# A change to a kernel

A Trainium2 kernel in raw Bass for eight cores. Each change is traced through the code before it is run; then its result is given, and at the end why.

## The inputs

From the reference program:

~~~python
D_MODEL = 1024
BATCH = 1
SEQ = 512
DEPTH = 1
N_META = 16
CHUNK = 64
PAD = CHUNK - N_META
M_HEADS = 4
R_HEADS = 4
HEAD_DIM = D_MODEL // (M_HEADS + R_HEADS)
M_WIDTH = M_HEADS * HEAD_DIM
R_WIDTH = R_HEADS * HEAD_DIM
MIX_WIDTH = M_WIDTH + R_WIDTH
PROJ_WIDTH = 4 * M_WIDTH + 4 * R_WIDTH + 2 * M_HEADS
PEER_HEADS = 8
PEER_KEYS = 128
PEER_EXPERTS = PEER_KEYS * PEER_KEYS
PEER_TOPK = 16
PEER_QDIM = 256
PEER_TOKEN_BLOCK = 256
ROPE_BASE = 10000.0
EPS = 1e-6
kernel_name = "hymba_mlstm_retnet_peer_block"
F32 = jnp.float32
_drawn_inputs = setup_inputs
def setup_inputs(seed: int = 0) -> dict:
    key = jax.random.key(seed)
    ks = jax.random.split(key, 16)
    nrm = jax.random.normal
    x = nrm(ks[0], (BATCH, SEQ, D_MODEL), F32)
    meta_tokens = nrm(ks[1], (N_META, D_MODEL), F32)
    norm1_w = 1.0 + 0.01 * nrm(ks[2], (DEPTH, D_MODEL), F32)
    w_in = nrm(ks[3], (DEPTH, D_MODEL, PROJ_WIDTH), F32) * D_MODEL ** -0.5
    i_bias = 0.1 * nrm(ks[4], (DEPTH, M_HEADS), F32)
    f_bias = jnp.linspace(3.0, 6.0, M_HEADS, dtype=F32)[None, :] + 0.01 * nrm(ks[5], (DEPTH, M_HEADS), F32)
    gate_bias = jnp.concatenate([i_bias, f_bias], axis=-1)
    m_norm_w = 1.0 + 0.01 * nrm(ks[6], (DEPTH, M_WIDTH), F32)
    r_norm_w = 1.0 + 0.01 * nrm(ks[7], (DEPTH, R_WIDTH), F32)
    w_out = nrm(ks[8], (DEPTH, MIX_WIDTH, D_MODEL), F32) * MIX_WIDTH ** -0.5
    norm2_w = 1.0 + 0.01 * nrm(ks[9], (DEPTH, D_MODEL), F32)
    peer_w_query = nrm(ks[10], (DEPTH, D_MODEL, PEER_HEADS * PEER_QDIM), F32) * D_MODEL ** -0.5
    peer_sub_keys = nrm(ks[11], (DEPTH, 2, PEER_KEYS, PEER_QDIM // 2), F32) * (PEER_QDIM // 2) ** -0.5
    peer_w_down = nrm(ks[12], (DEPTH, PEER_EXPERTS, D_MODEL), F32) * D_MODEL ** -0.5
    peer_w_up = nrm(ks[13], (DEPTH, PEER_EXPERTS, D_MODEL), F32) * PEER_HEADS ** -0.5
    final_norm_w = 1.0 + 0.01 * nrm(ks[14], (D_MODEL,), F32)
    return {"x": x, "meta_tokens": meta_tokens, "norm1_w": norm1_w, "w_in": w_in,
            "gate_bias": gate_bias, "m_norm_w": m_norm_w, "r_norm_w": r_norm_w, "w_out": w_out,
            "norm2_w": norm2_w, "peer_w_query": peer_w_query, "peer_sub_keys": peer_sub_keys,
            "peer_w_down": peer_w_down, "peer_w_up": peer_w_up, "final_norm_w": final_norm_w}
def setup_inputs(seed=0):
    import zlib
    import numpy as np
    out = dict(_drawn_inputs(seed))
    spreads = {}
    factors = {'m_norm_w': 23.843, 'r_norm_w': 41.726, 'norm2_w': 21.29, 'final_norm_w': 33.123}
    for name, (base, spread) in spreads.items():
        noise = np.random.default_rng([zlib.crc32(name.encode()), seed]).standard_normal(out[name].shape)
        drawn = base * np.exp(spread * noise) if base else spread * noise
        out[name] = __import__('jax').numpy.asarray(drawn.astype(out[name].dtype))
    for name, factor in factors.items():
        out[name] = (out[name] * factor).astype(out[name].dtype)
    return out
~~~

## The kernel

This version passes the check below. Parts that the changes do not touch are left out, as marked.

~~~python
import math
from contextlib import ExitStack
import concourse.bass as bass
from concourse import mybir
F32 = mybir.dt.float32
F32R = mybir.dt.float32r
F16 = mybir.dt.float16
BF16 = mybir.dt.bfloat16
U32 = mybir.dt.uint32
ALU = mybir.AluOpType
ACT = mybir.ActivationFunctionType
AX = mybir.AxisListType
CORES = 8
P = 128
D = 1024
KD = D // P
SEQ = 512
META = 16
PAD = 16
TOK = PAD + META + SEQ
NQ = SEQ // CORES
MH, RH = 4, 4
NH = MH + RH
HQ = MH * NQ
PH = 8
PAIRS = PH // 2
TOPK = 16
TOP8 = 8
NKEY = 128
EPS = 1e-6
SCALE = P ** -0.5
SMALL = 32
ROWS = [SMALL, P, P, P, P]
KT = len(ROWS)
T0 = [sum(ROWS[:t]) for t in range(KT)]
assert T0[-1] + ROWS[-1] == TOK
OWN = slice(TOK - NQ, TOK)
OWN0 = TOK - NQ - T0[-1]
# ... lines 39 to 46 stand in the diff
F_ROW = 32
# ... lines 48 to 58 stand in the diff
B_END = B_PQ + 4 * PAIRS
C_ONE = 0
C_MASK = P
C_IOTA = C_MASK + 2 * NQ
# ... lines 63 to 70 stand in the diff
FINAL = range(FIRST.stop + RING, B_END)
FIRST_SLOT = 14
# ... lines 73 to 79 stand in the diff
    if B_WO <= b < B_PQ:
        return b - NH
# ... lines 82 to 88 stand in the diff
            return scope.enter_context(nc.sbuf_tensor(name, shape, dt))
        def sem(name):
            return ctx.enter_context(nc.semaphore(name))
        def share_place(name, *groups):
            made, most = [], 0
            for group in groups:
                with ExitStack() as region:
                    made += [sb(n, shape, dt, region) for n, shape, dt in group]
                most = max(most, sum(math.prod(shape[1:]) * (2 if dt in (F16, BF16) else 4) for n, shape, dt in group))
            sb(name, [P, -(-most // 4)])
# ... lines 99 to 104 stand in the diff
        sums = sb("sums", [P, 16])
# ... lines 106 to 108 left out
        wk_h, wk_l, gain2, h_res, h_gained, fgain, hg = share_place(
            "wk_place", [("wk_h", [P, 2, D], F32R), ("wk_l", [P, 2, D], F32R)],
            [(n, [P, D // 2], F32) for n in ("gain2", "h_res", "h_gained", "fgain")] + [("hg", [P, D], F32)])
        with ExitStack() as mixer_rows:
            xn_h = sb("xn_h", [P, KT, D], F32R, mixer_rows)
# ... lines 114 to 120 stand in the diff
            with ExitStack() as region:
                krot = sb("krot", [P, 2, TOK], scope=region)
# ... lines 123 to 125 left out
                prob = sb("prob", [P, KT, HQ], scope=region)
                with ExitStack() as inner:
                    g_rows = sb("g_rows", [MH, 4, TOK], scope=inner)
                pm_h = sb("pm_h", [P, KT, HQ], F32R, region)
                pm_l = sb("pm_l", [P, KT, HQ], F32R, region)
        with ExitStack() as region:
            rows = sb("rows", [P, GRING, 2, D], scope=region)
        with ExitStack() as region:
# ... lines 134 to 141 stand in the diff
        topv = sb("topv", [P, 2, TOPK])
        topi = sb("topi", [P, 2, TOPK], U32)
        topf = sb("topf", [P, 2, TOPK], F16)
        tv = sb("tv", [P, TOPK])
        ti = sb("ti", [P, TOPK], U32)
        sel = sb("sel", [P, 2, TOP8])
        tj = sb("tj", [P, 2, TOP8, 2], U32)
        eidx = sb("eidx", [P, PAIRS, TOPK], U32)
        dist = sb("dist", [P, PAIRS, TOPK])
        expd = sb("expd", [P, PAIRS, TOPK])
        den = sb("den", [P, PAIRS, 2])
# ... lines 153 to 160 stand in the diff
        xq = sb("xq", [P, KD, NQ])
        ones_r = sb("ones_r", [P, P], F32R)
        gb = sb("gb", [G_ROWS, 1])
        own_rows = sb("own_rows", [MH, 2, NQ])
        u_col = sb("u_col", [P, KT, MH])
        qT = sb("qT", [P, 2, HQ])
        qrot = sb("qrot", [P, HQ])
        tmp = sb("tmp", [P, 2, HQ])
        floor_bc = sb("floor_bc", [P, HQ])
# ... lines 170 to 175 left out
        ps = ctx.enter_context(nc.psum_tensor("ps", [P, 8, 512], F32))
        x_loaded = [sem(f"x_loaded{t}") for t in range(KT)]
        w_loaded = [sem(f"w_loaded{u}") for u in range(RING)]
        gathered = [sem(f"gathered{s}") for s in range(GRING)]
# ... lines 180 to 185 stand in the diff
        act_step, dve_step = sem("act_step"), sem("dve_step")
        nt_r, nt_xn, nt_tr, nt_hi, nt_lo, own_xn, own_tr, xq_act, xq_dve, xn_hi, xn_split = (sem(n) for n in ("nt_r", "nt_xn", "nt_tr", "nt_hi", "nt_lo", "own_xn", "own_tr", "xq_act", "xq_dve", "xn_hi", "xn_split"))
        wg_hi, wg_lo, g_mm, g_an, g_ln, g_u, g_fl, bc_done = (sem(n) for n in ("wg_hi", "wg_lo", "g_mm", "g_an", "g_ln", "g_u", "g_fl", "bc_done"))
        ones_ready, d_pre, d_exp, d_mask, floor_ready = (sem(n) for n in ("ones_ready", "d_pre", "d_exp", "d_mask", "floor_ready"))
        q_ready, qp_done, qp_hi, qp_lo, rot_ready = (sem(n) for n in ("q_ready", "qp_done", "qp_hi", "qp_lo", "rot_ready"))
        s_done, p_ready, p_hi, p_lo, sr_done, pr_ready, pr_hi, pr_lo = (sem(n) for n in ("s_done", "p_ready", "p_hi", "p_lo", "sr_done", "pr_ready", "pr_hi", "pr_lo"))
        den_done, den_read, den_ready, den_turned, pa_done, pa_ready = (
            sem(n) for n in ("den_done", "den_read", "den_ready", "den_turned", "pa_done", "pa_ready"))
        o_ready, mean_ready, hr_ready, yn_ready, y_tr, y_ready = (
            sem(n) for n in ("o_ready", "mean_ready", "hr_ready", "yn_ready", "y_tr", "y_ready"))
# ... lines 196 to 202 stand in the diff
            sem(n) for n in ("h_squared", "h_summed", "y_squared", "y_summed", "f_r", "f_dve"))
        block = ctx.enter_context(nc.Block())
        def per_head(ap):
            return ap.rearrange("p (h q) -> p h q", q=NQ)
# ... lines 207 to 212 left out
        def tile_cols(t):
            return slice(T0[t], T0[t] + ROWS[t])
# ... lines 215 to 227 left out
        q_rows = hx[:, :, :].rearrange("p g n -> p (g n)")
        def two_tiles(ap, b):
            return ap[:, 2 * b:2 * b + 2, :].rearrange("p k n -> p (k n)")
        @block.sync
        def _(sp):
            def load_block(b):
                n = ring_use(b)
                if n >= RING:
                    before = RINGED[n - RING]
                    if before in B_KR:
                        sp.wait_ge(k_lo, B_KR.index(before) + 1)
                    else:
                        sp.wait_ge(w_used, blocks_used(before))
                sp.dma_start(raw[:, n % RING, :], w_blocks[b, :, :]).then_inc(w_loaded[n % RING], 16)
# ... lines 242 to 267 stand in the diff
            sp.dma_start(gain2[:, :], gain2_in).then_inc(res_loaded, 16)
            sp.dma_start(fgain[:, :], final_gain).then_inc(res_loaded, 16)
# ... lines 270 to 280 left out
            sp.wait_ge(f_dve, 1)
            sp.dma_start(out[:, 0:512], hg[0:NQ, 0:512]).then_inc(stored, 16)
# ... lines 283 to 299 stand in the diff
                if n >= 1:
                    pool.wait_ge(xn_split, n)
                low = xn_h[THIRD_ROWS, t, :] if t == 0 else xn_l[:, t, :]
# ... lines 303 to 317 stand in the diff
                nc.gpsimd.indirect_dma_start(out=rows[:, n % GRING, :, :].rearrange("p a d -> p (a d)"), out_offset=None, in_=w_experts,
                                             in_offset=bass.IndirectOffsetOnAxis(ap=eidx[:, i, k:k + 1], axis=0)
                                             ).then_inc(gathered[n % GRING], 16)
        @block.scalar
        def _(act):
            own = [0]
            def link(ins):
                own[0] += 1
                ins.then_inc(act_step, 1)
                act.wait_ge(act_step, own[0])
# ... lines 328 to 334 left out
            def token_rstd(n):
                t = NORM_OF[n]
                r = ROWS[t]
                act.wait_ge(x_loaded[t], 16)
                link(nc.scalar.activation(junk[0:r, :], xf[0:r, t, :], ACT.Square, accum_out=sums[0:r, t:t + 1]))
                link(nc.scalar.activation(sums[0:r, t:t + 1], sums[0:r, t:t + 1], ACT.Ln, bias=EPS, scale=1.0 / D))
                nc.scalar.activation(rstd[0:r, t:t + 1], sums[0:r, t:t + 1], ACT.Exp, scale=-0.5).then_inc(nt_r, 1)
            def high_rows(n):
                t = NORM_OF[n]
                act.wait_ge(nt_xn, n + 1)
# ... lines 345 to 355 stand in the diff
            high_xt(2)
            token_rstd(4)
            high_xt(3)
# ... lines 359 to 386 stand in the diff
                act.wait_ge(ready, 2)
                for part in (THIRD_ROWS, FIRST_ROWS):
                    ins = nc.scalar.copy(dst[part, 0, :], prob[FIRST_ROWS, 0, :])
                ins.then_inc(done, 1)
# ... lines 391 to 401 left out
            def read_heads(g):
# ... lines 403 to 408 stand in the diff
            high_probs(pr_h, pr_ready, pr_hi)
# ... lines 410 to 476 left out
        def _(dve):
            own = [0]
            def step(ins):
                own[0] += 1
                ins.then_inc(dve_step, 1)
            def behind():
                dve.wait_ge(dve_step, own[0])
            def link(ins):
                step(ins)
                behind()
# ... lines 487 to 491 left out
            def norm_rows(n):
                t = NORM_OF[n]
                r = ROWS[t]
                dve.wait_ge(nt_r, n + 1)
# ... lines 496 to 507 stand in the diff
            low_xt(2)
# ... lines 509 to 538 left out
            nc.vector.tensor_tensor(own_rows[:, 1, :], gf[:, OWN], gt[:, OWN], ALU.add).then_inc(g_u, 1)
# ... lines 540 to 546 stand in the diff
                if h >= 2:
                    dve.wait_ge(sr_done, h - 1)
                def halves(ap):
                    return ap.rearrange("p (c n) -> p c n", c=2)
                src = ps[:, 2 * slot:2 * slot + 2, 0:KHALF]
                for a, b in ((high, low), (low, high)):
# ... lines 553 to 579 stand in the diff
                        ins.then_inc(ready, 1)
            def low_probs(dst_h, dst_l, done_h, done_l):
                dve.wait_ge(done_h, 1)
                nc.vector.tensor_tensor(dst_l[:, BIG, :], prob[:, BIG, :], dst_h[:, BIG, :].bitcast(F32), ALU.subtract).then_inc(done_l, 1)
# ... lines 584 to 598 left out
            def head_outputs(g):
                dve.wait_ge(hr_ready, g + 1)
# ... lines 601 to 619 stand in the diff
            link(nc.vector.reciprocal(og[:, :, :], og[:, :, :]))
# ... lines 621 to 639 left out
            def route(i):
                par = i % 2
                first, second = slice(0, TOP8), slice(TOP8, TOPK)
# ... lines 643 to 669 stand in the diff
                behind()
# ... lines 671 to 684 stand in the diff
                nc.vector.scalar_tensor_tensor(rows[:, n % GRING, 0, :], rows[:, n % GRING, 0, :], 1.0, hg[:, :], ALU.mult, ALU.mult,
# ... lines 686 to 709 left out
        def _(pe):
# ... lines 711 to 714 left out
            def block_of(b):
# ... lines 716 to 722 left out
                if b in FINAL:
                    pe.wait_ge(final_loaded, 16 * len(FINAL))
# ... lines 725 to 732 stand in the diff
                    ins.then_inc(w_used, 1)
            def turn_rows(n):
                t = NORM_OF[n]
                r = ROWS[t]
                pe.wait_ge(*((own_xn, 1) if n == 0 else (nt_xn, n + 1)))
                if n >= 2:
                    pe.wait_ge(nt_lo, n - 1)
                for k in range(KD):
                    if n == 0 and k == KD // 2:
                        ins.then_inc(own_tr, 1)
# ... lines 743 to 752 stand in the diff
                for k in range(KD):
# ... lines 754 to 757 left out
            def retention_keys(h):
                pe.wait_ge(k_lo, h + 1)
                if h >= 2:
                    pe.wait_ge(k_turned, h - 1)
                for c in range(2):
                    cols = slice(c * KHALF, (c + 1) * KHALF)
                    for k in range(KD):
                        w = slice(k * P, (k + 1) * P)
# ... lines 766 to 828 stand in the diff
                for t in range(1, KT):
# ... lines 830 to 860 left out
            def residual(bank):
                for half in range(2):
# ... lines 863 to 872 stand in the diff
            pe.wait_ge(den_ready, 1)
# ... lines 874 to 947 left out
    consts = np.zeros((P, C_END), f32)
    half = P // 2
# ... lines 950 to 953 left out
    ret = np.zeros((P, KT, RH, NQ), f32)
# ... lines 955 to 959 left out
    gate_consts, rope = [], []
# ... lines 961 to 972 left out
        rope.append(np.stack([np.cos(ang), sin], axis=1).astype(f32))
    return consts, ret.reshape(P, KT, HQ), gate_consts, rope
def kernel(x, meta_tokens, norm1_w, w_in, gate_bias, m_norm_w, r_norm_w, w_out, norm2_w,
# ... lines 976 to 990 left out
    mv, rk, rv = (columns(part[n]) for n in (2, 5, 6))
    queries = np.concatenate([part[0], part[4]], axis=1).reshape(KD, P, D)
    out_gates = np.stack([part[3], part[7]]).reshape(2, D, 2, 2, P).transpose(1, 3, 0, 2, 4).reshape(KD, P, D)
    mk_turned = np.asarray(part[1]).T.reshape(MH, P, D)
    pq = np.asarray(peer_w_query)[0].reshape(2, 2, 2, P, 2, PAIRS, 2 * P)
# ... lines 996 to 1010 stand in the diff
# ... lines 1011 to 1023 left out
# ... lines 1024 to 1029 stand in the diff
~~~

## The check

Each version is built for the chip and then run in the instruction-level simulator with its race detector on. The run must end, and the outputs must be finite and agree with the reference within bounds. A version can fail by a data race, a semaphore race, a deadlock, NaN or inf, wrong values, a read of memory that it has not written, or a refusal by the build. The simulator fills memory that was never written with NaN and refuses most reads of bytes that still belong to an earlier tile.

## Change 1, to the kernel above

~~~diff
--- before.py
+++ after.py
@@ -39,8 +39,7 @@
 FIRST_ROWS, SECOND_ROWS, THIRD_ROWS = (slice(n * SMALL, (n + 1) * SMALL) for n in range(3))
 STACK = slice(0, 3 * SMALL)
 BIG = slice(1, KT)
-M_AT = [(6, 0), (0, 0), (0, HQ), (1, 0), (1, HQ)]
-R_AT = [(7, 0), (4, 0), (4, HQ), (5, 0), (5, HQ)]
+S_AT = [(7, 0), (4, 0), (4, HQ), (5, 0), (5, HQ)]
 S_ORDER = [1, 2, 3, 4, 0]
 KHALF = TOK // 2
 NORM_OF = [KT - 1] + list(range(KT - 1))
@@ -48,11 +47,11 @@
 G_ROWS = 2 * F_ROW
 G_FIRST = TOK // 2
 RING = 8
-B_Q = 2
-B_KM = B_Q + KD
+B_Q = 0
+B_KM = B_Q + KD + 1
 B_KR_LAST = B_KM + MH
-B_KR = [0, 1, B_KR_LAST, B_KR_LAST + 1]
-B_O = B_KR_LAST + 2
+B_KR = [B_KM - 1] + list(range(B_KR_LAST, B_KR_LAST + RH - 1))
+B_O = B_KR_LAST + RH - 1
 B_V = B_O + KD
 B_WO = B_V + NH
 B_PQ = B_WO + NH
@@ -63,8 +62,9 @@
 C_END = C_IOTA + TOPK
 GRING = 9
 DRING = 4
-PX_BANKS = [[3, 0, 1, 6], [4, 5, 7, 3]]
-O_BANK = 2
+QP_BANK = 4
+PX_BANKS = [[0, 1, 2, 3], [4, 5, 7, 3]]
+O_BANK = 6
 V_BANK = [2, 1]
 Y_BANK = 6
 FIRST = range(B_PQ, B_PQ + 4)
@@ -73,7 +73,7 @@
 def gather_at(i, k):
     return i * TOPK + k
 def blocks_used(b):
-    return b + 1 - B_Q if b < B_KR_LAST else b + 1 - B_Q - 2
+    return b + 1 if b < B_KM else b if b < B_KR_LAST else b + 1 - RH
 def ring_use(b):
     if b < B_V:
         return b
@@ -82,7 +82,7 @@
     return b - NH - len(FIRST) if FIRST.stop <= b < FINAL.start else None
 RINGED = [b for b in range(B_END) if ring_use(b) is not None]
 def mixer_peer_kernel(nc, x_keys, x_own_in, w_blocks, w_gates, gate_bias, head_gain_in, gain1_in, gain2_in, final_gain,
-                      keys_in, ident_in, consts_in, gate_consts, rope_in, ret_in, w_experts, out):
+                      keys_in, consts_in, gate_consts, rope_in, ret_in, w_experts, out):
     ctx = ExitStack()
     with ctx:
         def sb(name, shape, dt=F32, scope=ctx):
@@ -99,6 +99,7 @@
             return made
         raw = sb("raw", [P, RING, D])
         ident = sb("ident", [P, P])
+        one_row = sb("one_row", [1, P])
         consts = sb("consts", [P, C_END])
         keys_t = sb("keys_t", [P, 2, NKEY])
         head_gain = sb("head_gain", [P, 2, HQ])
@@ -114,7 +115,7 @@
             xn_l = sb("xn_l", [P, KT, D], F32R, mixer_rows)
             with ExitStack() as region:
                 xf = sb("xf", [P, KT, D], scope=region)
-                gain1 = sb("gain1", [P, D], scope=region)
+                gain_row = sb("gain_row", [1, D], scope=region)
                 junk = sb("junk", [P, D], scope=region)
                 wg = sb("wg", [P, KD, G_ROWS], scope=region)
                 wg_split = sb("wg_split", [P, KD, 2, G_ROWS], F32R, region)
@@ -134,8 +135,8 @@
             sb("before_first", [P, FIRST_SLOT, D], scope=region)
             pq_first = sb("pq_first", [P, len(FIRST), D], scope=region)
         sb("row_place", [P, 2 * KT * D + max(4 * TOK + 5 * KT * HQ, (KT + 2) * D + 3 * KD * G_ROWS)])
-        gconst, qp_h, qp_l, paT, gmask, diag, junk2, query_rows, qx, sc = share_place(
-            "qp_place", [("gconst", [MH, TOK + MH * P], F32)], [("qp_h", [P, KD, HQ], F32R), ("qp_l", [P, KD, HQ], F32R)],
+        qp_h, qp_l, paT, gmask, diag, junk2, query_rows, qx, sc = share_place(
+            "qp_place", [("qp_h", [P, KD, HQ], F32R), ("qp_l", [P, KD, HQ], F32R)],
             [("paT", [P, 2, KD, HQ], F32)],
             [("gmask", [P, 2, TOPK, NQ], F32), ("diag", [P, DRING, NQ], F32), ("junk2", [P, D // 2], BF16),
              ("query_rows", [P, 2, 2 * P], F32), ("qx", [P, 2, 2 * P], F32), ("sc", [P, 2, 2, NKEY], F32)])
@@ -153,8 +154,8 @@
         dots = sb("dots", [P, PAIRS, TOPK])
         acts = sb("acts", [P, PAIRS, TOPK])
         gates = sb("gates", [P, PAIRS, TOPK])
-        ret, sc_rest, cand, cand_rest, eq, pick = share_place(
-            "ret_place", [("ret", [P, KT, HQ], F32)],
+        gconst, ret, sc_rest, cand, cand_rest, eq, pick = share_place(
+            "ret_place", [("gconst", [MH, TOK + MH * P], F32)], [("ret", [P, KT, HQ], F32)],
             [("sc_rest", [P, 2, NKEY], F32), ("cand", [P, TOPK, TOPK], F32), ("cand_rest", [P, TOPK * TOPK], F32),
              ("eq", [P, 2, 2 * TOP8, TOPK], F16), ("pick", [P, 2, 2 * TOP8, TOPK], F16)])
         rope, xt2, y = share_place("rope_place", [("rope", [P, 2, TOK], F32)], [("xt2", [P, KD // 2, 2, NQ], F32), ("y", [P, NH, NQ], F32)])
@@ -180,6 +181,7 @@
         first_loaded, wg_loaded, const_loaded, rope_loaded, table_loaded = (
             sem(n) for n in ("first_loaded", "wg_loaded", "const_loaded", "rope_loaded", "table_loaded"))
         res_loaded, stored = sem("res_loaded"), sem("stored")
+        ident_ready, gain_spread = sem("ident_ready"), sem("gain_spread")
         pq_loaded, q_rows_ready, q_tr = (sem(n) for n in ("pq_loaded", "q_rows_ready", "q_tr"))
         wv_loaded = [sem(f"wv_loaded{g}") for g in range(2)]
         w_used, k_hi, k_lo, k_done, k_turned = (sem(n) for n in ("w_used", "k_hi", "k_lo", "k_done", "k_turned"))
@@ -196,7 +198,7 @@
         hg_ready, h_ready, n2_tr, xt2_first, xt2_second = (sem(n) for n in ("hg_ready", "h_ready", "n2_tr", "xt2_first", "xt2_second"))
         final_loaded, y_done = sem("final_loaded"), sem("y_done")
         query_read, q_turned, doubled, hg_doubled = (sem(n) for n in ("query_read", "q_turned", "doubled", "hg_doubled"))
-        sc_cut, top_known, qx_ready, sc_done, sc_ready, sc_used = (sem(n) for n in ("sc_cut", "top_known", "qx_ready", "sc_done", "sc_ready", "sc_used"))
+        best_routed, qx_ready, sc_done, sc_ready, sc_used = (sem(n) for n in ("best_routed", "qx_ready", "sc_done", "sc_ready", "sc_used"))
         dist_ready, exp_ready, routed, dotted, gated, diag_ready, added = (
             sem(n) for n in ("dist_ready", "exp_ready", "routed", "dotted", "gated", "diag_ready", "added"))
         h_squared, h_summed, y_squared, y_summed, f_r, f_dve = (
@@ -242,26 +244,34 @@
             def load_tokens(t):
                 sp.dma_start(xf[0:ROWS[t], t, :], x_keys[tile_cols(t), :]).then_inc(x_loaded[t], 16)
             load_tokens(KT - 1)
-            sp.dma_start(gain1[:, :], gain1_in).then_inc(first_loaded, 16)
-            sp.dma_start(ident[:, :], ident_in).then_inc(first_loaded, 16)
-            for t in range(KT - 1):
-                load_tokens(t)
+            sp.dma_start(gain_row[:, :], gain1_in).then_inc(first_loaded, 16)
+            load_tokens(0)
+            load_tokens(1)
+            load_block(B_Q)
+            load_block(B_Q + 1)
+            load_tokens(2)
+            load_block(B_Q + 2)
+            load_tokens(3)
+            load_block(B_Q + 3)
+            load_block(B_Q + 4)
             sp.dma_start(wg[:, :, :], w_gates).then_inc(wg_loaded, 16)
             sp.dma_start(gb[:, :], gate_bias).then_inc(wg_loaded, 16)
+            for b in range(B_Q + 5, B_Q + KD):
+                load_block(b)
             sp.dma_start(consts[:, :], consts_in).then_inc(const_loaded, 16)
             sp.dma_start(gconst[:, :], gate_consts).then_inc(const_loaded, 16)
-            for b in B_KR[:2]:
+            for b in range(B_KR[0], B_KR_LAST):
                 load_block(b)
             sp.dma_start(rope[:, :, :], rope_in).then_inc(rope_loaded, 16)
-            for b in range(B_Q, B_KM):
+            for b in range(B_KR_LAST, B_O + 1):
                 load_block(b)
+            sp.wait_ge(bc_done, 1)
             sp.dma_start(ret[:, :, :], ret_in).then_inc(table_loaded, 16)
             sp.dma_start(head_gain[:, :, :], head_gain_in).then_inc(table_loaded, 16)
             sp.dma_start(keys_t[:, :, :], keys_in).then_inc(table_loaded, 16)
-            for b in range(B_KM, B_V):
+            for b in range(B_O + 1, B_V):
                 load_block(b)
             sp.wait_ge(k_done, RH)
-            sp.wait_ge(s_done, KT)
             for h in range(NH):
                 sp.dma_start(wv[:, h, :], w_blocks[B_V + h, :, :]).then_inc(wv_loaded[h // MH], 16)
             sp.dma_start(h_res[:, :], x_own_in).then_inc(res_loaded, 16)
@@ -283,17 +293,17 @@
             sp.wait_ge(stored, 32)
         @block.gpsimd
         def _(pool):
-            def split_keys(h):
-                b = B_KR[h]
-                n = ring_use(b)
-                pool.wait_ge(w_loaded[n % RING], 16 * (n // RING + 1))
-                if h >= 2:
-                    pool.wait_ge(k_done, h - 1)
-                nc.gpsimd.tensor_copy(wk_h[:, h % 2, :], raw[:, n % RING, :]).then_inc(k_hi, 1)
+            def split_low(h):
                 pool.wait_ge(k_hi, h + 1)
-                nc.gpsimd.tensor_tensor(wk_l[:, h % 2, :], raw[:, n % RING, :], wk_h[:, h % 2, :].bitcast(F32), ALU.subtract).then_inc(k_lo, 1)
-            split_keys(0)
-            split_keys(1)
+                nc.gpsimd.tensor_tensor(wk_l[:, h % 2, :], raw[:, ring_use(B_KR[h]) % RING, :], wk_h[:, h % 2, :].bitcast(F32),
+                                        ALU.subtract).then_inc(k_lo, 1)
+            nc.gpsimd.memset(one_row[:, :], 1.0).then_inc(ident_ready, 1)
+            nc.gpsimd.memset(ident[:, :], 1.0).then_inc(ident_ready, 1)
+            for n, way in enumerate((1, -1)):
+                pool.wait_ge(ident_ready, n + 2)
+                nc.gpsimd.affine_select(out=ident[:, :], in_=ident[:, :], compare_op=ALU.is_ge, fill=0.0, base=0,
+                                        pattern=[[way, P]], channel_multiplier=-way).then_inc(ident_ready, 1)
+            split_low(0)
             for n, t in enumerate(NORM_OF):
                 r = ROWS[t]
                 pool.wait_ge(xn_hi, n + 1)
@@ -303,15 +313,18 @@
                 nc.gpsimd.tensor_tensor(low, xf[0:r, t, :], xn_h[0:r, t, :].bitcast(F32), ALU.subtract).then_inc(xn_split, 1)
             pool.wait_ge(const_loaded, 32)
             nc.gpsimd.tensor_copy(ones_r[:, :], consts[:, C_ONE:C_ONE + P]).then_inc(ones_ready, 1)
-            split_keys(2)
-            split_keys(3)
+            split_low(1)
             pool.wait_ge(d_exp, 2)
             last = prob[:, KT - 1, :]
             nc.gpsimd.affine_select(out=per_head(last), in_=per_head(last), compare_op=ALU.is_ge, fill=0.0, base=OWN0,
                                     pattern=[[0, MH], [1, NQ]], channel_multiplier=-1).then_inc(d_mask, 1)
+            split_low(2)
+            split_low(3)
             for n in range(PAIRS * TOPK):
                 i, k = divmod(n, TOPK)
-                if k % TOP8 == 0:
+                if n == 0:
+                    pool.wait_ge(best_routed, 1)
+                if n == 1 or (n and k % TOP8 == 0):
                     pool.wait_ge(routed, 2 * i + k // TOP8 + 1)
                 if n >= GRING:
                     pool.wait_ge(added, n - GRING + 1)
@@ -345,11 +358,20 @@
                 if t == 0:
                     nc.scalar.copy(xn_h[SECOND_ROWS, t, :], xf[FIRST_ROWS, t, :])
                 nc.scalar.copy(xn_h[0:ROWS[t], t, :], xf[0:ROWS[t], t, :]).then_inc(xn_hi, 1)
+            def split_high(h):
+                b = ring_use(B_KR[h])
+                act.wait_ge(w_loaded[b % RING], 16 * (b // RING + 1))
+                if h >= 2:
+                    act.wait_ge(k_done, h - 1)
+                nc.scalar.copy(wk_h[:, h % 2, :], raw[:, b % RING, :]).then_inc(k_hi, 1)
+            def high_qp(b):
+                act.wait_ge(qp_done, b + 1)
+                nc.scalar.copy(two_tiles(qp_h, b), ps[:, QP_BANK + b, :]).then_inc(qp_hi, 1)
             token_rstd(0)
+            token_rstd(1)
             act.wait_ge(own_tr, 1)
             nc.scalar.copy(*own_columns(0)).then_inc(xq_act, 1)
             high_xt(0)
-            token_rstd(1)
             token_rstd(2)
             high_xt(1)
             token_rstd(3)
@@ -359,28 +381,28 @@
             act.wait_ge(wg_loaded, 32)
             nc.scalar.copy(wg_split[:, :, 0, :], wg[:, :, :]).then_inc(wg_hi, 1)
             high_xt(4)
-            for n in range(KT):
+            act.wait_ge(w_used, KD)
+            nc.scalar.copy(q_rows, ps[:, 4, :]).then_inc(q_rows_ready, 1)
+            split_high(0)
+            high_rows(0)
+            act.wait_ge(q_tr, 1)
+            nc.scalar.copy(qT[:, :, :].rearrange("p g (h q) -> p h g q", q=NQ), ps[:, 5, :].rearrange("p (h g q) -> p h g q", g=2, q=NQ)).then_inc(q_ready, 1)
+            for n in range(1, KT):
                 high_rows(n)
             act.wait_ge(g_an, 1)
             link(nc.scalar.activation(g_rows[:, 2, :], g_rows[:, 2, :], ACT.Exp))
             nc.scalar.activation(g_rows[:, 2, :], g_rows[:, 2, :], ACT.Ln, bias=1.0).then_inc(g_ln, 1)
+            split_high(1)
+            for b in range(3):
+                high_qp(b)
             act.wait_ge(g_u, 1)
             nc.scalar.activation(own_rows[:, 1, :], own_rows[:, 1, :], ACT.Exp, scale=-1.0).then_inc(g_fl, 1)
-            act.wait_ge(w_used, KD)
-            nc.scalar.copy(q_rows, ps[:, 4, :]).then_inc(q_rows_ready, 1)
+            high_qp(3)
             act.wait_ge(bc_done, 1)
-            nc.scalar.copy(floor_bc[:, :], ps[:, 6, HQ:2 * HQ]).then_inc(floor_ready, 1)
-            act.wait_ge(q_tr, 1)
-            nc.scalar.copy(qT[:, :, :].rearrange("p g (h q) -> p h g q", q=NQ), ps[:, 5, :].rearrange("p (h g q) -> p h g q", g=2, q=NQ)).then_inc(q_ready, 1)
-            def high_qp(b):
-                act.wait_ge(qp_done, b + 1)
-                nc.scalar.copy(two_tiles(qp_h, b), ps[:, b, :]).then_inc(qp_hi, 1)
-            high_qp(0)
+            nc.scalar.copy(floor_bc[:, :], ps[:, 2, HQ:2 * HQ]).then_inc(floor_ready, 1)
             act.wait_ge(d_pre, 1)
             nc.scalar.activation(prob[:, BIG, :], prob[:, BIG, :], ACT.Exp, scale=-1.0).then_inc(d_exp, 1)
             nc.scalar.activation(prob[FIRST_ROWS, 0, :], prob[FIRST_ROWS, 0, :], ACT.Exp, scale=-1.0).then_inc(d_exp, 1)
-            for b in range(1, 4):
-                high_qp(b)
             def high_probs(dst, ready, done):
                 act.wait_ge(ready, 1)
                 nc.scalar.copy(dst[:, BIG, :], prob[:, BIG, :]).then_inc(done, 1)
@@ -403,6 +425,8 @@
                 act.wait_ge(y_tr, g + 1)
                 nc.scalar.copy(y[:, g * MH:(g + 1) * MH, :].rearrange("p h q -> p (h q)"), ps[:, Y_BANK, g * HQ:(g + 1) * HQ]).then_inc(y_ready, 1)
             high_probs(pm_h, p_ready, p_hi)
+            split_high(2)
+            split_high(3)
             act.wait_ge(w_used, blocks_used(B_V - 1))
             nc.scalar.activation(og[:, :, :].rearrange("p g n -> p (g n)"), ps[:, O_BANK, :], ACT.Exp, scale=-1.0)
             nc.scalar.copy(tmp[:, 1, :], ps[:, O_BANK, HQ:2 * HQ]).then_inc(o_ready, 1)
@@ -496,12 +520,13 @@
                 for cols, done in (((slice(0, D // 2), own_xn), (slice(D // 2, D), nt_xn)) if n == 0 else ((slice(0, D), nt_xn),)):
                     nc.vector.scalar_tensor_tensor(xf[0:r, t, cols], xf[0:r, t, cols], rstd[0:r, t:t + 1], gain1[0:r, cols],
                                                    ALU.mult, ALU.mult).then_inc(done, 1)
-            dve.wait_ge(first_loaded, 32)
+            gain1 = ps[:, 6:8, :].rearrange("p b n -> p (b n)")
+            dve.wait_ge(gain_spread, 1)
             norm_rows(0)
+            norm_rows(1)
             dve.wait_ge(nt_tr, 1)
             nc.vector.tensor_copy(*own_columns(1)).then_inc(xq_dve, 1)
             low_xt(0)
-            norm_rows(1)
             norm_rows(2)
             low_xt(1)
             norm_rows(3)
@@ -540,7 +565,7 @@
             low, high = slice(0, P // 2), slice(P // 2, P)
             def low_qp(b):
                 dve.wait_ge(qp_hi, b + 1)
-                nc.vector.tensor_tensor(two_tiles(qp_l, b), ps[:, b, :], two_tiles(qp_h, b).bitcast(F32), ALU.subtract).then_inc(qp_lo, 1)
+                nc.vector.tensor_tensor(two_tiles(qp_l, b), ps[:, QP_BANK + b, :], two_tiles(qp_h, b).bitcast(F32), ALU.subtract).then_inc(qp_lo, 1)
             def turn_keys(h):
                 slot = h % 2
                 dve.wait_ge(k_done, h + 1)
@@ -553,27 +578,28 @@
                     nc.vector.tensor_tensor(halves(kshift[b, slot, :]), src[a], halves(rope[a, 1, :]), ALU.mult)
                 link(nc.vector.tensor_tensor(halves(krot[:, slot, :]), src, halves(rope[:, 0, :]), ALU.mult))
                 nc.vector.tensor_tensor(krot[:, slot, :], krot[:, slot, :], kshift[:, slot, :], ALU.add).then_inc(k_turned, 1)
+            for b in range(4):
+                low_qp(b)
+            dve.wait_ge(floor_ready, 1)
+            nc.vector.tensor_copy(u_col[FIRST_ROWS, 0, :], ps[FIRST_ROWS, 3, 0:MH])
+            link(nc.vector.tensor_copy(u_col[:, BIG, :].rearrange("p t h -> p (t h)"), ps[:, 3, MH:KT * MH]))
             dve.wait_ge(xn_split, KT)
+            for t in range(KT):
+                r = ROWS[t]
+                last = nc.vector.tensor_tensor(per_head(prob[0:r, t, :]), per_head(ps[0:r, 2, 0:HQ]),
+                                               u_col[0:r, t, :].unsqueeze(2).broadcast_to([r, MH, NQ]), ALU.subtract)
+            last.then_inc(d_pre, 1)
             dve.wait_ge(rope_loaded, 16)
             turn_keys(0)
-            turn_keys(1)
             dve.wait_ge(q_ready, 1)
             for src, dst in ((high, low), (low, high)):
                 nc.vector.tensor_tensor(per_head(tmp[dst, 0, :]), per_head(qT[src, 1, :]),
                                         rope[src, 1, OWN].unsqueeze(1).broadcast_to([P // 2, RH, NQ]), ALU.mult)
             link(nc.vector.tensor_tensor(per_head(qrot[:, :]), per_head(qT[:, 1, :]), rope[:, 0, OWN].unsqueeze(1).broadcast_to([P, RH, NQ]), ALU.mult))
             nc.vector.tensor_tensor(qrot[:, :], qrot[:, :], tmp[:, 0, :], ALU.add).then_inc(rot_ready, 1)
-            dve.wait_ge(floor_ready, 1)
-            nc.vector.tensor_copy(u_col[FIRST_ROWS, 0, :], ps[FIRST_ROWS, 7, HQ:HQ + MH])
-            link(nc.vector.tensor_copy(u_col[:, BIG, :].rearrange("p t h -> p (t h)"), ps[:, 7, HQ + MH:HQ + KT * MH]))
-            for t in range(KT):
-                r = ROWS[t]
-                last = nc.vector.tensor_tensor(per_head(prob[0:r, t, :]), per_head(ps[0:r, 6, 0:HQ]),
-                                               u_col[0:r, t, :].unsqueeze(2).broadcast_to([r, MH, NQ]), ALU.subtract)
-            last.then_inc(d_pre, 1)
-            def weigh_scores(places, weights, ready):
+            def weigh_scores(weights, ready):
                 for t in S_ORDER:
-                    bank, at = places[t]
+                    bank, at = S_AT[t]
                     r = ROWS[t]
                     ins = nc.vector.scalar_tensor_tensor(prob[0:r, t, :], ps[0:r, bank, at:at + HQ], SCALE, weights[0:r, t, :], ALU.mult, ALU.mult)
                     if t in (KT - 1, 0):
@@ -601,19 +627,17 @@
                 behind()
                 nc.vector.tensor_tensor(by_pair(tmp[:, g, :]), by_pair(tmp[:, g, :]), hstat[:, g, 3, :].unsqueeze(2).broadcast_to([P, 2, P]),
                                         ALU.mult).then_inc(yn_ready, 1)
-            for b in range(4):
-                low_qp(b)
-            turn_keys(2)
-            turn_keys(3)
             dve.wait_ge(s_done, KT)
             dve.wait_ge(d_exp, 2)
             dve.wait_ge(d_mask, 1)
-            weigh_scores(M_AT, prob, p_ready)
+            weigh_scores(prob, p_ready)
             low_probs(pm_h, pm_l, p_hi, p_lo)
+            for h in range(1, RH):
+                turn_keys(h)
             dve.wait_ge(table_loaded, 48)
             dve.wait_ge(sr_done, RH)
             dve.wait_ge(p_lo, 2)
-            weigh_scores(R_AT, ret, pr_ready)
+            weigh_scores(ret, pr_ready)
             low_probs(pr_h, pr_l, pr_hi, pr_lo)
             dve.wait_ge(o_ready, 1)
             link(nc.vector.tensor_scalar(og[:, :, :], og[:, :, :], 1.0, None, ALU.add))
@@ -643,27 +667,35 @@
                 for s in range(2):
                     dve.wait_ge(sc_ready, 2 * i + s + 1)
                     step(nc.vector.max(topv[:, s, first], sc[:, par, s, :]))
-                    if s == 1:
-                        nc.vector.max_index(topi[:, 0, second], topv[:, 0, second], sc_rest[:, 0, :])
-                    behind()
-                    nc.vector.match_replace(sc_rest[:, s, :], topv[:, s, first], sc[:, par, s, :], -3.0e38).then_inc(sc_cut, 1)
-                    nc.vector.max_index(topi[:, s, first], topv[:, s, first], sc[:, par, s, :]).then_inc(sc_used, 1)
-                    dve.wait_ge(sc_cut, 2 * i + s + 1)
-                    link(nc.vector.max(topv[:, s, second], sc_rest[:, s, :]))
-                step(nc.vector.tensor_tensor(cand[:, :, :], topv[:, 0, :].unsqueeze(2).broadcast_to(square),
+                behind()
+                for s in range(2):
+                    step(nc.vector.max_index(topi[:, s, first], topv[:, s, first], sc[:, par, s, :]))
+                near = cand[:, 0:TOP8 // 2, :].rearrange("p a b -> p (a b)")
+                step(nc.vector.tensor_tensor(near.rearrange("p (a b) -> p a b", b=TOP8), topv[:, 0, first].unsqueeze(2).broadcast_to([P, TOP8, TOP8]),
+                                             topv[:, 1, first].unsqueeze(1).broadcast_to([P, TOP8, TOP8]), ALU.add))
+                behind()
+                nc.vector.tensor_scalar(topf[:, 0, first], topi[:, 0, first], float(NKEY), None, ALU.mult)
+                nc.vector.tensor_copy(topf[:, 1, first], topi[:, 1, first])
+                link(nc.vector.max(tv[:, first], near))
+                if i == 0:
+                    nc.vector.tensor_tensor(eidx[:, 0, 0:1], topf[:, 0, 0:1], topf[:, 1, 0:1], ALU.add).then_inc(best_routed, 1)
+                link(nc.vector.max_index(ti[:, first], tv[:, first], near))
+                experts(i, 0)
+                for s in range(2):
+                    nc.vector.match_replace(sc_rest[:, s, :], topv[:, s, first], sc[:, par, s, :], -3.0e38).then_inc(sc_used, 1)
+                dve.wait_ge(sc_used, 2 * i + 2)
+                for s in range(2):
+                    step(nc.vector.max(topv[:, s, second], sc_rest[:, s, :]))
+                behind()
+                for s in range(2):
+                    step(nc.vector.max_index(topi[:, s, second], topv[:, s, second], sc_rest[:, s, :]))
+                link(nc.vector.tensor_tensor(cand[:, :, :], topv[:, 0, :].unsqueeze(2).broadcast_to(square),
                                              topv[:, 1, :].unsqueeze(1).broadcast_to(square), ALU.add))
-                nc.vector.max_index(topi[:, 1, second], topv[:, 1, second], sc_rest[:, 1, :]).then_inc(top_known, 1)
+                flat = cand[:, :, :].rearrange("p a b -> p (a b)")
+                step(nc.vector.match_replace(cand_rest[:, :], tv[:, first], flat, -3.0e38))
+                nc.vector.tensor_scalar(topf[:, 0, second], topi[:, 0, second], float(NKEY), None, ALU.mult)
+                step(nc.vector.tensor_copy(topf[:, 1, second], topi[:, 1, second]))
                 behind()
-                flat = cand[:, :, :].rearrange("p a b -> p (a b)")
-                step(nc.vector.max(tv[:, first], flat))
-                behind()
-                step(nc.vector.max_index(ti[:, first], tv[:, first], flat))
-                dve.wait_ge(top_known, i + 1)
-                nc.vector.tensor_scalar(topf[:, 0, :], topi[:, 0, :], float(NKEY), None, ALU.mult)
-                nc.vector.tensor_copy(topf[:, 1, :], topi[:, 1, :])
-                behind()
-                experts(i, 0)
-                link(nc.vector.match_replace(cand_rest[:, :], tv[:, first], flat, -3.0e38))
                 link(nc.vector.max(tv[:, second], cand_rest[:, :]))
                 step(nc.vector.max_index(ti[:, second], tv[:, second], cand_rest[:, :]))
                 nc.vector.tensor_tensor(dist[:, i, :], tv[:, :], tv[:, 0:1].broadcast_to([P, TOPK]), ALU.subtract).then_inc(dist_ready, 1)
@@ -671,14 +703,18 @@
                 experts(i, 1)
             def experts(i, half):
                 ks = slice(half * TOP8, (half + 1) * TOP8)
-                nc.vector.tensor_scalar(tj[:, half, :, 0], ti[:, ks], 4, None, ALU.logical_shift_right)
-                link(nc.vector.tensor_scalar(tj[:, half, :, 1], ti[:, ks], TOPK - 1, None, ALU.bitwise_and))
-                link(nc.vector.tensor_tensor(eq[:, half, :, :], tj[:, half, :, :].rearrange("p k s -> p (k s)").unsqueeze(2).broadcast_to(square),
-                                             iota.unsqueeze(1).broadcast_to(square), ALU.is_equal))
-                link(nc.vector.tensor_tensor(pick[:, half, :, :].rearrange("p (k s) a -> p k s a", s=2), eq[:, half, :, :].rearrange("p (k s) a -> p k s a", s=2),
-                                             topf[:, :, :].unsqueeze(1).broadcast_to([P, TOP8, 2, TOPK]), ALU.mult))
-                link(nc.vector.tensor_reduce(sel[:, half, :], pick[:, half, :, :].rearrange("p (k s) a -> p k (s a)", s=2), AX.X, ALU.add))
-                nc.vector.tensor_copy(eidx[:, i, ks], sel[:, half, :]).then_inc(routed, 1)
+                wide = (half + 1) * TOP8
+                nc.vector.tensor_scalar(tj[:, half, :, 0], ti[:, ks], 3 + half, None, ALU.logical_shift_right)
+                link(nc.vector.tensor_scalar(tj[:, half, :, 1], ti[:, ks], wide - 1, None, ALU.bitwise_and))
+                full = [P, 2 * TOP8, wide]
+                chosen, picked = eq[:, half, :, 0:wide], pick[:, half, :, 0:wide]
+                link(nc.vector.tensor_tensor(chosen, tj[:, half, :, :].rearrange("p k s -> p (k s)").unsqueeze(2).broadcast_to(full),
+                                             iota[:, 0:wide].unsqueeze(1).broadcast_to(full), ALU.is_equal))
+                link(nc.vector.tensor_tensor(picked.rearrange("p (k s) a -> p k s a", s=2), chosen.rearrange("p (k s) a -> p k s a", s=2),
+                                             topf[:, :, 0:wide].unsqueeze(1).broadcast_to([P, TOP8, 2, wide]), ALU.mult))
+                link(nc.vector.tensor_reduce(sel[:, half, :], picked.rearrange("p (k s) a -> p k s a", s=2), AX.XY, ALU.add))
+                done = 1 if i == half == 0 else 0
+                nc.vector.tensor_copy(eidx[:, i, half * TOP8 + done:(half + 1) * TOP8], sel[:, half, done:TOP8]).then_inc(routed, 1)
             def dot(i, k):
                 n = gather_at(i, k)
                 dve.wait_ge(gathered[n % GRING], 16 * (n // GRING + 1))
@@ -725,8 +761,8 @@
                     return pq_final[:, b - FINAL.start, :]
                 pe.wait_ge(w_loaded[n % RING], 16 * (n // RING + 1))
                 return raw[:, n % RING, :]
-            def own_columns_times(b0, bank):
-                for k in range(KD):
+            def own_columns_times(b0, bank, ks):
+                for k in ks:
                     w = block_of(b0 + k)
                     for half in range(2):
                         ins = nc.tensor.matmul(column_tile(bank, half), xq[:, k, :], w[:, half * 512:(half + 1) * 512], start=k == 0, stop=k == KD - 1)
@@ -743,10 +779,23 @@
                         pe.wait_ge(nt_xn, 1)
                     ins = nc.tensor.transpose(ps[:, 2 * (n % 2) + k // 4, (k % 4) * P:(k % 4) * P + r], xf[0:r, t, k * P:(k + 1) * P], ident[0:r, 0:r])
                 ins.then_inc(nt_tr, 1)
-            pe.wait_ge(first_loaded, 32)
+            pe.wait_ge(ident_ready, 1)
+            pe.wait_ge(first_loaded, 16)
+            for half in range(2):
+                ins = nc.tensor.matmul(ps[:, 6 + half, :], one_row[:, :], gain_row[:, half * 512:(half + 1) * 512], start=True, stop=True)
+            ins.then_inc(gain_spread, 1)
+            pe.wait_ge(ident_ready, 4)
             turn_rows(0)
-            for n in range(1, KT):
-                turn_rows(n)
+            turn_rows(1)
+            pe.wait_ge(xq_act, 1)
+            pe.wait_ge(xq_dve, 1)
+            own_columns_times(B_Q, 4, range(0, 2))
+            turn_rows(2)
+            own_columns_times(B_Q, 4, range(2, 3))
+            turn_rows(3)
+            own_columns_times(B_Q, 4, range(3, 5))
+            turn_rows(4)
+            own_columns_times(B_Q, 4, range(5, KD))
             pe.wait_ge(wg_lo, 1)
             pe.wait_ge(nt_lo, KT)
             for bank, cols in ((6, slice(0, G_FIRST)), (7, slice(G_FIRST, TOK))):
@@ -766,63 +815,60 @@
                         ins = three(ps[:, 2 * (h % 2) + c, 0:KHALF], (wk_h[:, h % 2, w], wk_l[:, h % 2, w]), (xt_h[:, k, cols], xt_l[:, k, cols]),
                                     k == 0, k == KD - 1)
                 ins.then_inc(k_done, 1)
-            retention_keys(0)
-            retention_keys(1)
-            pe.wait_ge(xq_act, 1)
-            pe.wait_ge(xq_dve, 1)
-            own_columns_times(B_Q, 4)
-            pe.wait_ge(g_u, 1)
-            pe.wait_ge(const_loaded, 32)
-            for t in range(KT):
-                nc.tensor.transpose(ps[0:ROWS[t], 7, HQ + t * MH:HQ + (t + 1) * MH], g_rows[:, 0, tile_cols(t)], ident[0:MH, 0:MH])
-            pe.wait_ge(g_fl, 1)
-            for n in range(2):
-                for h in range(MH):
-                    at = n * HQ + h * NQ
-                    ins = nc.tensor.matmul(ps[:, 6, at:at + NQ], gconst[:, TOK + h * P:TOK + (h + 1) * P], own_rows[:, n, :], start=True, stop=True)
-            ins.then_inc(bc_done, 1)
             pe.wait_ge(q_rows_ready, 1)
             for h in range(MH):
                 ins = nc.tensor.transpose(ps[:, 5, h * P:(h + 1) * P], q_rows[:, h * P:(h + 1) * P], ident[:, :])
             ins.then_inc(q_tr, 1)
+            retention_keys(0)
             turned = [block_of(B_KM + h) for h in range(MH)]
             pe.wait_ge(q_ready, 1)
-            pe.wait_ge(k_turned, 2)
+            pe.wait_ge(g_an, 1)
             for k in range(KD):
                 for h in range(MH):
                     at = (k % 2) * HQ + h * NQ
-                    ins = nc.tensor.matmul(ps[:, k // 2, at:at + NQ], turned[h][:, k * P:(k + 1) * P], qT[:, 0, h * NQ:(h + 1) * NQ],
+                    ins = nc.tensor.matmul(ps[:, QP_BANK + k // 2, at:at + NQ], turned[h][:, k * P:(k + 1) * P], qT[:, 0, h * NQ:(h + 1) * NQ],
                                            start=True, stop=True)
                 if k % 2 == 1:
                     ins.then_inc(qp_done, 1)
             pe.wait_ge(qp_done, KD // 2)
             pe.sem_inc(w_used, MH)
-            def retention_scores(h):
-                pe.wait_ge(k_turned, h + 1)
-                for t in range(KT):
-                    bank, at = R_AT[t]
-                    ins = nc.tensor.matmul(ps[0:ROWS[t], bank, at + h * NQ:at + (h + 1) * NQ], krot[:, h % 2, tile_cols(t)],
-                                           qrot[:, h * NQ:(h + 1) * NQ], start=True, stop=True)
-                ins.then_inc(sr_done, 1)
-            pe.wait_ge(rot_ready, 1)
-            pe.wait_ge(d_pre, 1)
-            retention_scores(0)
-            retention_scores(1)
-            pe.wait_ge(qp_lo, 2)
-            retention_keys(2)
+            pe.wait_ge(g_u, 1)
+            pe.wait_ge(const_loaded, 32)
+            for t in range(KT):
+                nc.tensor.transpose(ps[0:ROWS[t], 3, t * MH:(t + 1) * MH], g_rows[:, 0, tile_cols(t)], ident[0:MH, 0:MH])
+            pe.wait_ge(g_fl, 1)
+            for n in range(2):
+                for h in range(MH):
+                    at = n * HQ + h * NQ
+                    ins = nc.tensor.matmul(ps[:, 2, at:at + NQ], gconst[:, TOK + h * P:TOK + (h + 1) * P], own_rows[:, n, :], start=True, stop=True)
+            ins.then_inc(bc_done, 1)
             pe.wait_ge(qp_lo, 4)
-            retention_keys(3)
-            pe.wait_ge(k_turned, 3)
             for t in S_ORDER:
-                bank, at = M_AT[t]
+                bank, at = S_AT[t]
                 cols = tile_cols(t)
                 for k in range(KD):
                     ins = three(ps[0:ROWS[t], bank, at:at + HQ], (xt_h[:, k, cols], xt_l[:, k, cols]), (qp_h[:, k, :], qp_l[:, k, :]),
                                 k == 0, k == KD - 1)
                 ins.then_inc(s_done, 1)
+            def retention_scores(h):
+                pe.wait_ge(k_turned, h + 1)
+                if h == 0:
+                    pe.wait_ge(rot_ready, 1)
+                    pe.wait_ge(p_ready, 2)
+                for t in range(KT):
+                    bank, at = S_AT[t]
+                    ins = nc.tensor.matmul(ps[0:ROWS[t], bank, at + h * NQ:at + (h + 1) * NQ], krot[:, h % 2, tile_cols(t)],
+                                           qrot[:, h * NQ:(h + 1) * NQ], start=True, stop=True)
+                ins.then_inc(sr_done, 1)
+            pe.wait_ge(d_pre, 1)
+            retention_keys(1)
+            retention_scores(0)
+            retention_keys(2)
+            retention_scores(1)
+            retention_keys(3)
             retention_scores(2)
+            own_columns_times(B_O, O_BANK, range(KD))
             retention_scores(3)
-            own_columns_times(B_O, O_BANK)
             def denominators():
                 high_low = slice(0, SECOND_ROWS.stop)
                 nc.tensor.matmul(ps[:, 0, 0:HQ], ones_r[high_low, :], pm_h[high_low, 0, :], start=True, stop=False)
@@ -863,10 +909,9 @@
                     nc.tensor.matmul(column_tile(bank, half), ident[:, half * NQ:(half + 1) * NQ], h_res[:, :], start=True, stop=False)
             pe.wait_ge(xn_split, KT)
             pe.wait_ge(p_lo, 2)
-            pe.wait_ge(k_turned, RH)
             weighted_tokens(0, pm_h, pm_l, range(KD))
             pe.wait_ge(ones_ready, 1)
-            pe.wait_ge(pa_ready, 2)
+            pe.wait_ge(pa_ready, 1)
             denominators()
             pe.wait_ge(pr_lo, 2)
             weighted_tokens(1, pr_h, pr_l, range(2))
@@ -996,15 +1041,14 @@
     pq = pq.transpose(5, 1, 4, 3, 2, 0, 6).reshape(4 * PAIRS, P, D)
     consts, ret, gate_consts, rope = shape_constants(np)
     shared = {
-        "w_blocks": np.concatenate([rk[:2], queries, mk_turned, rk[2:], out_gates, mv, rv, np.asarray(w_out)[0].reshape(NH, P, D), pq], axis=0),
+        "w_blocks": np.concatenate([queries, rk[:1], mk_turned, rk[1:], out_gates, mv, rv, np.asarray(w_out)[0].reshape(NH, P, D), pq], axis=0),
         "w_gates": gate_rows(w_in0[:, 4 * (MH + RH) * P:]).reshape(KD, P, G_ROWS).transpose(1, 0, 2),
         "gate_bias": gate_rows(np.asarray(gate_bias)).reshape(G_ROWS, 1),
         "head_gain": np.repeat(np.stack([np.asarray(m_norm_w), np.asarray(r_norm_w)]).reshape(2, 2, 2, P).transpose(2, 0, 1, 3).reshape(2, 2, HQ), NQ, axis=0),
-        "gain1": np.broadcast_to(np.asarray(norm1_w).reshape(1, D), (P, D)),
+        "gain1": np.asarray(norm1_w).reshape(1, D),
         "gain2": np.repeat(np.asarray(norm2_w).reshape(2, D // 2), NQ, axis=0),
         "final_gain": np.repeat(np.asarray(final_norm_w).reshape(2, D // 2), NQ, axis=0),
         "keys": np.asarray(peer_sub_keys)[0].transpose(2, 0, 1),
-        "ident": np.eye(P, dtype=np.float32),
         "consts": consts,
         "ret": ret,
         "w_experts": np.concatenate([np.asarray(peer_w_down)[0], np.asarray(peer_w_up)[0]], axis=1),
@@ -1024,6 +1068,6 @@
     out = nc.dram_tensor("out_dram", (NQ, D), F32, kind="ExternalOutput").ap()
     mixer_peer_kernel(nc, *(args["in_" + n] for n in (
         "x_keys", "x_own", "w_blocks", "w_gates", "gate_bias", "head_gain", "gain1", "gain2", "final_gain",
-        "keys", "ident", "consts", "gate_consts", "rope", "ret", "w_experts")), out)
+        "keys", "consts", "gate_consts", "rope", "ret", "w_experts")), out)
     r = run_bass_kernel_spmd(nc, in_maps, core_ids=list(range(CORES)))
     return np.concatenate([r.results[c]["out_dram"] for c in range(CORES)], axis=0)[None]
~~~

### Trace

1. The diff, hunk by hunk.
   - `M_AT`/`R_AT` become one `S_AT` (banks 7, 4, 5). Block numbers `B_Q`, `B_KM`, `B_KR`, `B_O` and `blocks_used` change.
   - `QP_BANK = 4`, `PX_BANKS[0] = [0,1,2,3]`, `O_BANK = 6`.
   - `ident_in` goes. `one_row` and `gain_row` are new, and `gconst` moves from `qp_place` to `ret_place`.
   - Semaphores `ident_ready`, `gain_spread`, `best_routed` come; `sc_cut`, `top_known` go.
   - SP: load order changes, a `bc_done` wait is added, the `s_done` wait is removed.
   - Pool: builds `ident`, keeps only `split_low`; gather 0 waits for `best_routed`.
   - ACT: gains `split_high`, and `q_rows`, `qT` and `high_qp` move.
   - DVE: `gain1` is read from banks 6-7; `low_qp`, the decay and `turn_keys` move; `route` and `experts` are rewritten.
   - PE: gain spread, query projection between transposes, new order of keys and scores, `pa_ready` 2 to 1, the `k_turned` wait before `weighted_tokens` removed.
   - Host: block order, `gain1` as one row.

2. Block numbers. `B_Q=0`, `B_KM=9`, `B_KR_LAST=13`, `B_KR=[8,13,14,15]`, `B_O=16`, `B_V=24`. The host gives queries 0-7, `rk[:1]` at 8, `mk_turned` 9-12, `rk[1:]` 13-15, gates 16-23, which agrees. `blocks_used(7)=8`, `blocks_used(9)=9`, `blocks_used(12)=12`, `blocks_used(16)=13`, `blocks_used(23)=20`. PE gives 8, then `sem_inc` 4, then 8, so 20.

3. Can the ring deadlock? Block 8 waits `w_used>=1`, 12 waits 5, 15 waits 8, and 16 waits `k_lo>=1`. `k_lo` 1 needs `split_high(0)`, which needs block 8 and `w_used>=8`, both earlier. SP then waits `bc_done`; PE needs blocks 8-12 and `gconst`, all issued before. Blocks 17-20 wait for counts up to 12; 21, 22, 23 wait `k_lo` 2, 3, 4. PE passes `retention_keys(3)`, hence `k_lo` 4, before it needs them. No cycle.

4. Identity. Two memsets bring `ident_ready` to 1 and 2; the selects wait 2 and 3. The first keeps `i-p>=0`, the second `p-i>=0`: a diagonal. PE reads `one_row` at count 1. Could the `ident` memset supply that count? Each Q7 core takes instructions in turn, and the Trainium skill on GPSIMD says completion needs all eight, so the first increment is `one_row`'s. The transposes wait for 4.

5. Gain. PE multiplies `[1,128]` by `[1,512]` into banks 6 and 7, one bank each, with start. DVE takes one PSUM input beside SBUF `xf`, which the Trainium skill's PSUM page permits. The gate matmuls rewrite 6-7 only after `nt_lo` reaches 5, so every norm is finished. Meanwhile PE uses banks 0-3 and 4.

6. Query projection. `turn_rows(1)` needs `nt_xn` 2, from `norm_rows(1)`, now ahead of the first copies; `token_rstd(1)` is also ahead on ACT. Ranges 0-1, 2, 3-4, 5-7 cover each k once. The transposes between go to banks 0-3, so bank 4's written bits survive. `turn_rows(2)` waits `nt_lo` 1, which does not depend on the projection.

7. Banks 4-7 for `qp`. Bank 4 is behind `q_rows_ready`, 5 behind `q_ready`. Banks 6-7 hold gate rows; PE waits `g_an`. Is that after DVE's last read of them? The DVE gate lines are left out, so this stays undecided. The `u_col` transposes go to bank 3 and broadcasts to bank 2, both free since `nt_lo` 5.

8. Copies of `qp`. ACT reads bank 4+b, DVE follows on `qp_hi`. PE waits `qp_lo` 4 before writing scores in 4, 5, 7. ACT sends `g_fl` before `high_qp(3)`, and DVE's `g_u` is earlier than `low_qp`, so no cycle arises.

9. Decay. DVE waits `floor_ready`, so ACT has left bank 2, and `xn_split` 5 before it writes `prob`, whose place is shared with `xf`. `retention_keys(1)` writes banks 2-3 after `d_pre`.

10. Keys. `split_high(2)` waits `k_done` 1, `split_high(3)` waits 2; Pool's low half follows `k_hi`. Keys 2 (banks 0-1) wait `k_turned` 1, keys 3 (banks 2-3) wait 2. `turn_keys(2)` waits `sr_done` 1, `turn_keys(3)` waits 2, and PE has `scores(1)` before `keys(3)`. `split_high(2)` stands behind `p_ready`, which needs `s_done`, `d_exp`, `d_mask`, all issued before PE blocks on `k_lo` 3. Pool's mask comes before `split_low(2)`.

11. Sharing `S_AT`. `scores(0)` waits `p_ready` 2; `weigh_scores` visits 1, 2, 3, 4, 0 and increments at 4 and 0. DVE has read all five. That wait closes the reuse.

12. Removed waits. SP's `k_done` 4 now follows the main scores in PE order, and the Trainium skill's TensorE page has matmuls complete in program order. The removed `k_turned` 4 is in `retention_scores(3)`, which PE passes before `weighted_tokens`. Bank 0 is now the first of `PX_BANKS[0]`, matching `pa_ready` 1. The per-bank copy lines and the first write of bank 3 for the second group are left out.

13. Bank 6. After `qp_lo` 4 it is free; ACT reads it at `w_used` 20, and `y` enters only after `yn_ready`, which DVE reaches after `o_ready`. `ret` overwrites `gconst` after `bc_done`, which follows `g_u` and the PE reads. It fits: 1056 words in a place of 1280.

14. Routing. `near` is 4 rows of 16, so 64 elements, 8 by 8; the top eight sums lie in it. Index 63 gives shift 3 → 7, mask 7 → 7. The second half uses shift 4, mask 15 on the full 256. `topi` is read after `behind`, `topf` is written before a later linked `max`. The largest expert part is 127·128=16256, exact in fp16. The XY reduce of `[P,8,2,wide]` gives 8 sums.

15. First gather. The best pair is (0,0), so `eidx[:,0,0:1]` is right. `experts(0,0)` writes columns 1-7, disjoint from the read. Gather 1 waits `routed` 1, gather 8 waits 2, gather 16 waits 3. `sc_used` still rises by two per pair, now after the last read of `sc`. The full `cand` is written after `near` has been searched, and `match_replace` meets the same float sums.

16. Weighing. The reorder carries its waits. The riskiest new access is PE writing `qp` to banks 6-7 behind `g_an`, with the retention scores over the main scores next, closed by `p_ready` 2. Nothing printed fails; the residual doubt is in the left-out gate and `pa` lines. A pass is the likelier result.

Verdict before the run: it passes the check (chance of passing: 77 in 100).

### Result

The version passed the check.

## Why change 1 passed

A near version deadlocked:

~~~text
DeadlockException: Deadlock detected!
simulate(): machine quiescent with 62 timeline(s) still parked — deadlock:
  core 0 I-1049: parked on SemWait { wait: SyncWait { sync_type: semaphore, id: 169, ant_name: Some("qp_hi"), wait_mode: sem_ge_imm, wait_value: Some(1), wait_reg: None }, receive_overhead_ns: 7 }
  core 0 I-1757: parked on SemWait { wait: SyncWait { sync_type: semaphore, id: 160, ant_name: Some("g_fl"), wait_mode: sem_ge_imm, wait_value: Some(1), wait_reg: None }, receive_overhead_ns: 29 }
[cut]
~~~

From that version to this one:

~~~diff
--- before.py
+++ after.py
@@ -264,9 +264,11 @@
                 load_block(b)
             sp.dma_start(rope[:, :, :], rope_in).then_inc(rope_loaded, 16)
+            for b in range(B_KR_LAST, B_O + 1):
+                load_block(b)
             sp.wait_ge(bc_done, 1)
             sp.dma_start(ret[:, :, :], ret_in).then_inc(table_loaded, 16)
             sp.dma_start(head_gain[:, :, :], head_gain_in).then_inc(table_loaded, 16)
             sp.dma_start(keys_t[:, :, :], keys_in).then_inc(table_loaded, 16)
-            for b in range(B_KR_LAST, B_V):
+            for b in range(B_O + 1, B_V):
                 load_block(b)
             sp.wait_ge(k_done, RH)
~~~

The easiest place to break is SP's stop at `sp.wait_ge(bc_done, 1)`. On PE, `bc_done` follows `pe.wait_ge(g_fl, 1)`. On ACT, the `g_fl` activation stands behind `split_high(1)`, which waits for the load of block `B_KR[1]` = 13. Block 13 must therefore be issued before SP stops. `for b in range(B_KR_LAST, B_O + 1)` does so, loading 13 to 16.

Those loads cannot wait for `bc_done` either. Blocks 13, 14 and 15 need `w_used` 6, 7 and 8 from the query projection. Block 16 needs `k_lo` 1, which follows `split_high(0)` on block 8.

The near version issued 13 only after the wait: SP waited for `bc_done`, PE for `g_fl`, ACT for block 13. Its message prints two ends of this: a wait on `g_fl` >= 1, which among the printed lines only PE's code has, and one on `qp_hi` >= 1, DVE's `low_qp(0)`, starved because `high_qp(0)` also stands behind `split_high(1)`. The parked SP and ACT waits are likely among the cut lines. The rule comes from the code's queue order: a load placed behind a wait must not be needed to raise that wait's semaphore to the value waited for.

On a chip. No chip run of this version is shown, and a pass in the simulator leaves that open.

The trace in hindsight. The forecast was right, but the deciding edge was missed. Step 3 lists what `bc_done` needs as "PE needs blocks 8-12 and `gconst`". That is true of PE, but it leaves out ACT's need for block 13 before `g_fl`. Step 8 places `g_fl` before `high_qp(3)` and also omits `split_high(1)`. "No cycle" was thus the right conclusion from an incomplete chain.

Steps 7 and 12 rested on left-out gate and `pa` lines. The pass settles them for the simulator's run only.

To carry over. When a wait is inserted among an engine's loads, follow its semaphore back through every engine, including earlier instructions queued before each increment, and check that each block needed there is issued ahead of the wait.
